# A change to a kernel

A Trainium2 kernel in raw Bass. Each change is traced through the code before it is run; then its result is given, and at the end why.

## The inputs

From the reference program:

~~~python
D_MODEL = 1024
BATCH = 1
SEQ = 256
DEPTH = 2
GRID_W = 64
CTX_LEN = 256
HEAD_DIM = 64
N_HEADS_TOTAL = D_MODEL // HEAD_DIM
A_HEADS = N_HEADS_TOTAL // 2
A_KV_HEADS = A_HEADS // 4
A_REP = A_HEADS // A_KV_HEADS
B_HEADS = N_HEADS_TOTAL // 4
C_HEADS = N_HEADS_TOTAL // 4
DIFF_DIM = HEAD_DIM // 2
WIN_H_MAX = 8
WIN_W = 16
Q_BLOCK = 128
FFN_DIM = ((8 * D_MODEL // 3 + 127) // 128) * 128
ROPE_THETA = 10000.0
EPS = 1e-6
IN_SIZES = (A_HEADS * HEAD_DIM, A_KV_HEADS * HEAD_DIM, A_KV_HEADS * HEAD_DIM,
            B_HEADS * HEAD_DIM, B_HEADS * HEAD_DIM, B_HEADS * HEAD_DIM,
            C_HEADS * HEAD_DIM, C_HEADS * HEAD_DIM, C_HEADS * HEAD_DIM)
IN_COLS = A_HEADS * HEAD_DIM + 2 * A_KV_HEADS * HEAD_DIM + 3 * B_HEADS * HEAD_DIM + 3 * C_HEADS * HEAD_DIM
MLA_HEADS = 8
QK_NOPE = 64
QK_ROPE = 32
V_HEAD = 64
Q_LORA = 256
KV_LORA = 256
ATTN_BLOCK = 128
SC_GROUPS = 8
SC_WIDTH = 512
SC_K = 3
CF_GROUPS = 8
CF_WIDTH = 512
CF_K = 31
GM_GROUPS = 4
def setup_inputs(seed=0):
    out = dict(first_inputs(seed))
    for name, value in second_inputs(seed + 1).items():
        if name != "x":
            out[name + "_2"] = value
    return out
def setup_inputs(seed=0):
    import zlib
    import numpy as np
    out = dict(_drawn_inputs(seed))
    spreads = {}
    factors = {'g_norm1': 8.0,
     'gq_a': 8.0,
     'gk_a': 8.0,
     'gq_b': 8.0,
     'gk_b': 8.0,
     'rpb_b': 24.377,
     'gq_c': 8.0,
     'gk_c': 8.0,
     'lambda_q1': 7.835,
     'lambda_k1': 6.635,
     'lambda_q2': 7.388,
     'lambda_k2': 3.907,
     'g_subln': 25.608,
     'g_norm2': 6.571,
     'conv_b': 7.327,
     'mla_q_norm_2': 24.17,
     'mla_kv_norm_2': 17.554,
     'cf_conv_b_2': 26.256,
     'cf_ln_b_2': 49.32,
     'gm_ln_b_2': 44.264,
     'gm_bs_2': 43.08,
     'gate_b_2': 51.872,
     'sc_conv_w_2': 4.088,
     'w_o_sc_2': 4.105,
     'cf_conv_w_2': 7.263,
     'cf_ln_g_2': 8.0,
     'w_o_cf_2': 6.704,
     'gm_ln_g_2': 8.0,
     'gm_ws_2': 6.24,
     'norm_mix_post_2': 8.0,
     'norm_ffn_pre_2': 8.0,
     'norm_ffn_post_2': 8.0}
    for name, (base, spread) in spreads.items():
        noise = np.random.default_rng([zlib.crc32(name.encode()), seed]).standard_normal(out[name].shape)
        drawn = base * np.exp(spread * noise) if base else spread * noise
        out[name] = __import__('jax').numpy.asarray(drawn.astype(out[name].dtype))
    for name, factor in factors.items():
        out[name] = (out[name] * factor).astype(out[name].dtype)
    return out
~~~

## The kernel

This version passes the check below. Parts that the changes do not touch are left out, as marked.

~~~python
import math
from contextlib import ExitStack
import concourse.bass as bass
from concourse import mybir
F32 = mybir.dt.float32
I32 = mybir.dt.int32
F32R = mybir.dt.float32r
ALU = mybir.AluOpType
ACT = mybir.ActivationFunctionType
AX = mybir.AxisListType.X
DEPTH = 2
SLOT = 2048
NRAW = 3
NSPLIT = 2
FT = 22
EPS = 1e-6
TILES = ["ka", "qa0", "qa1", "qa2", "qa3", "qb0", "qb1", "kb0", "kb1", "qc0", "qc1", "kc0", "kc1"]
KTILES = ["ka", "kb0", "kb1", "kc0", "kc1"]
# ... lines 19 to 21 left out
NROW = 34
# ... lines 23 to 29 left out
    par, n = {"c": (0, 16)}, 16
# ... lines 31 to 39 left out
class Tick:
    def __init__(self, sem, value):
        self.sem, self.value = sem, value
class Queue:
    def __init__(self, sem):
        self.sem, self.count, self.items, self.met = sem, 0, [], {}
    def wait(self, *ticks):
        for t in ticks:
# ... lines 48 to 51 left out
            elif self.met.get(id(t.sem), 0) < t.value:
                self.met[id(t.sem)] = t.value
                self.items.append(lambda e, t=t: e.wait_ge(t.sem, t.value))
    def do(self, fn, *ticks, inc=True):
        self.wait(*ticks)
        if not inc:
            self.items.append(fn)
            return None
        self.count += 1
        self.items.append(lambda e: fn(e).then_inc(self.sem, 1))
        return Tick(self.sem, self.count)
    def dma(self, fn, sem, value, *ticks):
        self.wait(*ticks)
        self.items.append(lambda e: fn(e).then_inc(sem, 16))
        return Tick(sem, value)
    def now(self):
        return Tick(self.sem, self.count)
class Buf:
    def __init__(self, ap):
        self.ap, self.free = ap, []
class Ring:
    def __init__(self, aps):
        self.bufs, self.n = [Buf(a) for a in aps], 0
    def take(self):
        b = self.bufs[self.n % len(self.bufs)]
        self.n += 1
# ... lines 78 to 87 stand in the diff
    ctx = ExitStack()
    with ctx:
        def sb(name, n, dt=F32):
            return ctx.enter_context(nc.sbuf_tensor(name, [128, n], dt))
        def sem(name):
            return ctx.enter_context(nc.semaphore(name))
        pe, act, dve, pool, sp = (Queue(sem(n)) for n in ("s_pe", "s_act", "s_dve", "s_pool", "s_sp"))
        XT = sb("XT", 2 * 8 * 256)[:].rearrange("p (s k n) -> p s k n", s=2, k=8)
        XB = [sb("X0", 4096, F32R), sb("X1", 4096, F32R)]
        R = sb("R", 13944)
        RAW = sb("RAW", NRAW * SLOT)
        WH = sb("WH", NSPLIT * SLOT, F32R)
        WL = sb("WL", NSPLIT * SLOT, F32R)
# ... lines 101 to 103 left out
        TMP = sb("TMP", 8 * 256)
        PB = sb("PB", 6 * 512)
        PTB = sb("PTB", 4 * 512)
        SM = sb("SM", 1100)
        RST = sb("RST", 512)
        RST2 = sb("RST2", 512)
        banks = [ctx.enter_context(nc.psum_tensor(f"ps{i}", [128, 512], F32))[:] for i in range(8)]
        PS, PT, LONG = Ring(banks[0:4]), Ring(banks[4:6]), Ring(banks[6:8])
        tmp = Ring([TMP[:, i * 256:(i + 1) * 256] for i in range(8)])
        pbuf = Ring([PB[:, i * 512:(i + 1) * 512] for i in range(4)])
        pbuf2 = Ring([PB[:, i * 512:(i + 1) * 512] for i in range(4, 6)])
        ptbuf = Ring([PTB[:, i * 512:(i + 1) * 512] for i in range(4)])
        stat = Ring([SM[:, i * 8:(i + 1) * 8] for i in range(16)])
        rst = [Buf(RST[:, 0:256]), Buf(RST[:, 256:512])]
        rst2 = [Buf(RST2[:, 0:256]), Buf(RST2[:, 256:512])]
        class Pair:
            def __init__(self, hi, lo):
                self.hi, self.lo = hi, lo
            def __getitem__(self, key):
                return Pair(self.hi[key], self.lo[key])
        X = [Pair(*(b[:, 2048 * i:2048 * i + 2048].rearrange("p (k n) -> p k n", k=8) for i in range(2))) for b in XB]
        actr = Ring([Pair(XB[1][:, 512 * i:512 * i + 256], XB[1][:, 512 * i + 256:512 * i + 512]) for i in range(8)])
# ... lines 126 to 128 left out
        def par(name, l=None):
            o, n = PAR[name if l is None else (name, l)]
            return PARS[:, o:o + n]
        ident, ones, eps = con("ident"), con("ones"), con("eps")
        sel = con("sel").rearrange("p (t r) -> p t r", t=13)
        selT = con("selT").rearrange("p (t r) -> p t r", t=13)
# ... lines 135 to 142 stand in the diff
        t_big = [None]
        def load_big(i, *waits):
            t_big[0] = act.dma(lambda e: e.dma_start(BIG[:], big_d[i]), s_big, 16 * (i + 1), *waits)
        load_big(0)
        def a_act(out, in_, f, *waits, **kw):
            return act.do(lambda e: e.activation(out, in_, f, **kw), *waits)
        def v_stt(out, a, s, b, o0, o1, *waits):
            return dve.do(lambda e: e.scalar_tensor_tensor(out=out, in0=a, scalar=s, in1=b, op0=o0, op1=o1), *waits)
        def v_tt(out, a, b, op, *waits, q=None):
            if q is pool:
                waits += (pool.now(),)
            return (q or dve).do(lambda e: e.tensor_tensor(out, a, b, op), *waits)
        def v_ts(out, a, s1, s2, o0, o1, *waits, q=None):
            if o1 is None:
                return (q or dve).do(lambda e: e.tensor_scalar(out, a, s1, None, o0), *waits)
            return (q or dve).do(lambda e: e.tensor_scalar(out, a, s1, s2, o0, o1), *waits)
        def v_copy(out, a, *waits, q=None):
            if q is pool:
                waits += (pool.now(),)
            return (q or dve).do(lambda e: e.tensor_copy(out, a), *waits)
        def v_rec(out, a, *waits):
            return dve.do(lambda e: e.reciprocal(out, a), *waits)
        def split(src, to, t, *waits):
            t1 = a_act(to.hi, src, ACT.Copy, t, *waits)
            t2 = v_tt(to.lo, src, to.hi.bitcast(F32), ALU.subtract, t1)
            return [t1, t2]
        class Weights:
            def __init__(self):
                self.n = self.loaded = self.ahead = 0
                self.t_raw, self.raw_free = [], {}
                self.order = {c: i for i, c in enumerate(c for c, w in enumerate(widths) if w[1])}
                self.parts, self.part_free = {}, {}
# ... lines 175 to 183 left out
            def split(self, i):
                o = self.order[i]
                if i in self.parts or (o >= NSPLIT and o - NSPLIT not in self.part_free):
                    return
                self.load()
                w, s, q = widths[i][0], i % NRAW, o % NSPLIT
                to = Pair(WH[:, q * SLOT:q * SLOT + w], WL[:, q * SLOT:q * SLOT + w])
                self.parts[i] = (to, split(RAW[:, s * SLOT:s * SLOT + w], to, self.t_raw[i], self.part_free.get(o - NSPLIT)))
                self.raw_free[i] = self.parts[i][1]
# ... lines 193 to 205 left out
            def release(self, i, tick):
                self.part_free[self.order[i]] = tick
                self.load()
            def next_raw(self):
# ... lines 210 to 215 stand in the diff
                self.raw_free[i] = tick
                self.load()
# ... lines 218 to 233 stand in the diff
                self.bank = LONG.take()
                self.tick = None
            def add(self, ap, *waits):
                b = tmp.take()
                t = a_act(b.ap, ap, ACT.Square, *waits, b.free)
                b.free = [t]
                self.pend.append((b, t))
                return t
            def flush(self, keep=0):
                while len(self.pend) > keep:
                    b, t = self.pend.pop(0)
                    i = self.i
                    self.i += 1
                    self.tick = pe.do(lambda e, b=b, i=i: e.matmul(self.bank.ap[:, 0:256], ones, b.ap,
                                                                   start=i == 0, stop=i == self.total - 1),
                                      t, self.bank.free if i == 0 else None, t_con)
                    b.free = [self.tick]
            def rstd(self, size, out):
                self.flush()
                t = a_act(out.ap, self.bank.ap[:, 0:256], ACT.Sqrt, self.tick, out.free, scale=1.0 / size, bias=eps)
                self.bank.free = [t]
                return v_rec(out.ap, out.ap, t)
        def attend(units, between=None):
# ... lines 257 to 313 left out
            for i in range(n + 2):
                if i < n:
                    state[i] = [[softmax(units[i], s) for s in units[i]["subs"]]]
                if 1 <= i <= n:
                    state[i - 1].append(turn(units[i - 1], state[i - 1][0]))
                if i >= 2:
                    ts.append(values(units[i - 2], state[i - 2][1]))
# ... lines 321 to 327 stand in the diff
        LAM = SM[:, 264:272]
        SUBG = SM[:, 272:273]
        LP = SM[:, 288:320]
        QT = R[:, 0:4096].rearrange("p (t n) -> p t n", t=8)
        PK = R[:, 4096:11264].rearrange("p (t n) -> p t n", t=14)
        V = R[:, 11264:13824].rearrange("p (t n) -> p t n", t=4)
        KRAW = [b[:, 0:1280].rearrange("p (t n) -> p t n", t=5) for b in (PTB, PB)]
        COT = RST2[:].rearrange("p (t n) -> p t n", t=2)
        QTILES = [t for t in TILES if t[0] == "q"]
# ... lines 337 to 372 stand in the diff
                b = tmp.take()
                t = v_stt(b.ap, XT[:, st, k], AB[:, st, k:k + 1], rst[st].ap, ALU.mult, ALU.mult, t_r, t_a, b.free)
                sh_k = MOD[:, st, 8 * sh + k:8 * sh + k + 1]
# ... lines 376 to 385 stand in the diff
            def fold(keep):
                while len(pend) > keep:
                    name, b, t = pend.pop(0)
                    i = TILES.index(name)
                    tt = pe.do(lambda e, i=i, b=b, name=name: e.matmul(comp.ap[0:NROW, 0:256], sel[:, i, :], b.ap, start=name == names[0],
                                                                     stop=name == names[-1]),
                               t, comp.free if name == names[0] else None, t_con)
                    b.free = [tt]
                    raw["sum"] = tt
            t_v = None
            nt = len(names)
            cols = slice(256 * st, 256 * st + 256)
            for c in range((nt + 5) // 2):
                w, i, t_w = W.next()
                w = view(w, 8)
                for half in range(2):
                    j = 2 * c + half
                    if j < nt:
# ... lines 404 to 410 stand in the diff
                        o = QT[:, QTILES.index(name), cols] if name[0] == "q" else KRAW[st][:, KTILES.index(name), :]
                        t2 = a_act(o, bank.ap[:, 0:256], ACT.Copy, before)
                        bank.free = [t2]
# ... lines 414 to 419 stand in the diff
                    vo = (0, 128, 384)[p]
                    for tt in range(2):
# ... lines 422 to 436 stand in the diff
            names, r, cols = raw["names"], rst2[st], slice(256 * st, 256 * st + 256)
            scaled = {}
            for i in range(len(names) + 1):
                if i < len(names):
# ... lines 441 to 447 stand in the diff
                    turned = st == 0 and kind != "b"
                    src = QT[:, QTILES.index(name), cols] if name[0] == "q" else KRAW[st][:, KTILES.index(name), :]
                    if name[0] == "q" or turned:
                        t = v_stt(src, src, g, bank.ap[:, 0:256], ALU.mult, ALU.mult, t, raw[name], t_g)
# ... lines 452 to 459 left out
                if j >= 0 and st == 0 and names[j][1] != "b":
# ... lines 461 to 469 left out
                    if name[0] == "q":
                        t = v_tt(src, src, b.ap, ALU.add, t1, t2)
                    else:
                        f = FIRST[kind] + (128 // d) * int(name[2:] or 0)
                        for x in range(128 // d):
# ... lines 475 to 484 stand in the diff
                    w = view(w, 8)
                    bk = []
# ... lines 487 to 496 stand in the diff
                        a, t_a = tiles.pop(2 * j + kk)
                        for m in range(8):
                            first = j == 0 and kk == 0
                            t = lin(accb[m // 2].ap[:, 256 * (m % 2):256 * (m % 2) + 256],
                                    [(w[:, kk, 128 * m:128 * m + 128], a.ap)], t_w, t_a, accb[m // 2].free if first else None,
                                    start=first and m % 2 == 0, stop=j == FT // 2 - 1 and kk == 1, open_bank=True)
                        a.free = [t]
# ... lines 504 to 525 stand in the diff
                t = v_tt(LP, lam[:, 2 * i, :], lam[:, 2 * i + 1, :], ALU.mult, dve.now())
                t = dve.do(lambda e, i=i: e.tensor_reduce(LAM[:, i:i + 1], LP, AX, ALU.add), t)
            t = a_act(LAM[:, 2:4], LAM[:, 0:2], ACT.Exp, t)
# ... lines 529 to 562 stand in the diff
                        u = dict(nk=nk, ready=ready, qt=qt, ob=ob, done=keep(tile), neg=LAM[:, 5:6], subs=[])
                        for half in range(2):
                            if tile < 4:
                                ks, vo = [half], 64 * half
                            elif tile < 6:
                                h = 2 * (tile - 4) + half
                                ks, vo = [2 + h], 128 + 64 * h
                            else:
                                h = 2 * (tile - 6) + half
                                ks, vo = [6 + 2 * h, 7 + 2 * h], 384 + 64 * h
                            sub = dict(qk=[(q, PK[:, x, k0:k0 + nk]) for x in ks], v=[V[:, j, vo:vo + 64] for j in vt])
                            if tile in (4, 5) and st == 0:
                                sub["bias"], u["bias_t"] = bias[:, qt, h, :], t_bias
                            u["subs"].append(sub)
# ... lines 577 to 656 stand in the diff
        SCY = R[:, 2048:3072].rearrange("p (h n) -> p h n", h=4)
        V2 = R[:, 4096:5120].rearrange("p (h n) -> p h n", h=2)
        CQ = R[:, 5120:5632].rearrange("p (h n) -> p h n", h=2)
# ... lines 660 to 670 left out
        S = [Pair(*(XB[1][:, 2048 * i + 1024 * j:2048 * i + 1024 * j + 1024].rearrange("p (k n) -> p k n", k=4) for j in range(2)))
             for i in range(2)]
# ... lines 673 to 688 left out
        def rope2(ap, t):
# ... lines 690 to 692 left out
            t1 = v_tt(b.ap[pr], bank.ap[pr, 0:256], sinM, ALU.mult, t, b.free, t_rope)
            bank.free = [t1]
            t2 = v_tt(ap, ap, cosM, ALU.mult, t, t_rope, q=pool)
            t3 = v_tt(ap, ap, b.ap[pr], ALU.add, t1, t2)
# ... lines 697 to 713 stand in the diff
            return a_act(Y8[:, m], ap, ACT.Copy)
        def post_add(t_r, g, t_y, nxt):
            r = rst[0]
# ... lines 717 to 735 left out
        for l in range(DEPTH):
            phase = [pe.now(), act.now(), dve.now(), pool.now()]
            t_h = norm2(t_r[0], par("pre", l))
            t_pad = pool.do(lambda e: e.memset(R[:, 9216:10360], 0.0), phase)
            lows = []
            for i, (C, name) in enumerate(((CQ, "qn"), (CKV, "kvn"))):
                w, n, t_w = W.next()
# ... lines 743 to 749 stand in the diff
                W.release(n, t)
                lows.append((C, name, rst2[i], sq, t_c))
            w, n, t_w = W.next()
# ... lines 753 to 981 left out
            src, t_m = [], []
            free_h = pe.now()
            for m in range(8):
                src.append(S[1][:, m] if m < 4 else H[:, m])
                t_m.append(split(MG[:, m], src[m], t_mg[m], free_h))
            ss = SquareSum(8)
            for c in range(4):
# ... lines 989 to 995 stand in the diff
                W.release(n, t)
            t_n = ss.rstd(1024, rst[0])
            ss = SquareSum(8)
            post_add(t_n, par("post", l), t_y, ss)
            t_h = norm2(ss.rstd(1024, rst[0]), par("fpre", l))
# ... lines 1001 to 1038 left out
def lay_weights(a):
    import numpy as np
    out, widths = [], []
    def put(w, split=True):
        k, cols = w.shape[0] // 128, w.shape[1]
# ... lines 1044 to 1047 left out
    def cols(w, split=True, n=256):
        for c in range(w.shape[1] // n):
            put(w[:, n * c:n * c + n], split)
# ... lines 1051 to 1059 left out
    heads = [h for t in range(4) for h in (t, t + 4)]
    turn = np.concatenate([np.arange(64 * h, 64 * h + 64) for h in heads])
    for l in range(DEPTH):
        w = a["w_in"][l]
# ... lines 1064 to 1078 stand in the diff
        put(w[:, 0:256])
        put(w[:, 256:512])
        put(np.concatenate([np.zeros((1024, 64), np.float32), w[:, 512:544]], 1))
        sb_, sc_, sx, ca, cg, gu, gv, gates = (w[:, o:o + n] for o, n in (
# ... lines 1083 to 1100 left out
    PAR, n, _, _ = offsets()
# ... lines 1102 to 1144 left out
    _, _, CON, n = offsets()
    c = np.zeros((128, n), np.float32)
    def put(name, v, rows=slice(None)):
# ... lines 1148 to 1153 left out
    sel, selT = np.zeros((128, 13, NROW)), np.zeros((128, 13, 128))
# ... lines 1155 to 1165 left out
        half = d // 2
# ... lines 1167 to 1172 left out
    lo = np.clip(q - 8, 0, 48)
# ... lines 1174 to 1184 left out
    weights, widths = lay_weights(a)
# ... lines 1186 to 1198 left out
~~~

## The check

Each version is built for the chip and then run in the instruction-level simulator with its race detector on. The run must end, and the outputs must be finite and agree with the reference within bounds. A version can fail by a data race, a semaphore race, a deadlock, NaN or inf, wrong values, a read of memory that it has not written, or a refusal by the build. The simulator fills memory that was never written with NaN and refuses most reads of bytes that still belong to an earlier tile.

## Change 1, to the kernel above

~~~diff
--- before.py
+++ after.py
@@ -78,10 +78,9 @@
         return b
 FFN = []
 for _j in range(0, FT, 2):
+    FFN += [("up", _j), ("up", _j + 1)]
     if _j:
-        FFN += [("up", _j), ("down", _j // 2 - 1), ("up", _j + 1)]
-    else:
-        FFN += [("up", 0), ("up", 1)]
+        FFN.append(("down", _j // 2 - 1))
 FFN.append(("down", FT // 2 - 1))
 def build(nc, w_d, par_d, con_d, big_d, x_d, pos_d, out_d, widths):
     PAR, npar, CON, ncon = offsets()
@@ -135,8 +134,7 @@
         s_con, s_par, s_x, s_c, s_pos, s_big, s_out = (sem(n) for n in ("s_con", "s_par", "s_x", "s_c", "s_pos", "s_big", "s_out"))
         s_w = [sem(f"s_w{i}") for i in range(NRAW)]
         t_par = act.dma(lambda e: e.dma_start(PARS[:], par_d), s_par, 16)
-        t_x = [act.dma(lambda e, i=i: e.dma_start(XT[:, i], x_d[:, i]), s, 16) for i, s in ((1, s_c), (0, s_x))]
-        t_x.reverse()
+        t_x = [act.dma(lambda e, i=i: e.dma_start(XT[:, i], x_d[:, i]), s, 16) for i, s in ((0, s_x), (1, s_c))]
         t_con = act.dma(lambda e: e.dma_start(CONS[:], con_d), s_con, 16)
         posb = SM[64:96, 836:1092].bitcast(I32)
         t_pos = act.dma(lambda e: e.dma_start(posb, pos_d), s_pos, 16)
@@ -210,6 +208,8 @@
                 i = self.n
                 self.n += 1
                 self.load()
+                if i + 1 < len(widths) and widths[i + 1][1] and self.loaded > i + 1:
+                    self.split(i + 1)
                 s = i % NRAW
                 return RAW[:, s * SLOT:s * SLOT + widths[i][0]], i, self.t_raw[i]
             def release_raw(self, i, tick):
@@ -218,16 +218,17 @@
         W = Weights()
         def view(p, k):
             return Pair(*(a.rearrange("p (k n) -> p k n", k=k) for a in (p.hi, p.lo)))
-        def group(out, pairs, *waits, start=True, stop=True, open_bank=False):
+        def group(out, pairs, *waits, at=None, start=True, stop=True, open_bank=False):
             n = len(pairs)
             t = None
             for i, (a, b) in enumerate(pairs):
                 t = pe.do(lambda e, a=a, b=b, i=i: e.matmul(out, a, b, start=start and i == 0, stop=stop and i == n - 1,
                                                            skip_group_check=open_bank),
-                          *(waits if i == 0 else ()), inc=i == n - 1)
+                          waits if i == 0 else None, at[i] if at else None, inc=i == n - 1)
             return t
-        def lin(out, pairs, *waits, **kw):
-            return group(out, [x for a, b in pairs for x in ((a.hi, b.hi), (a.hi, b.lo), (a.lo, b.hi))], *waits, **kw)
+        def lin(out, pairs, *waits, at=None, **kw):
+            return group(out, [x for a, b in pairs for x in ((a.hi, b.hi), (a.hi, b.lo), (a.lo, b.hi))], *waits,
+                         at=[t for t in at for _ in range(3)] if at else None, **kw)
         class SquareSum:
             def __init__(self, total):
                 self.total, self.i, self.pend = total, 0, []
@@ -321,7 +322,7 @@
                 if between is not None:
                     between()
             return ts
-        MOD = SM[:, 128:128 + 96].rearrange("p (s j) -> p s j", s=2)
+        MODS = [SM[:, o:o + 96].rearrange("p (s j) -> p s j", s=2) for o in (128, 320)]
         AB = SM[:, 224:224 + 16].rearrange("p (s k) -> p s k", s=2)
         SC = SM[:, 240:256].rearrange("p (k s) -> p k s", s=2)
         GS = SM[:, 256:264]
@@ -337,36 +338,42 @@
         FIRST = {"a": 0, "b": 2, "c": 6}
         t_silu = a_act(SC, par("c").rearrange("p (k s) -> p k s", s=2), ACT.Silu, t_par)
         t_pk = pool.do(lambda e: e.memset(R[:, 4096:11264], 0.0))
-        def ada(l, j0, j1, *waits):
-            to = LONG.take()
-            pend = []
-            def turn():
-                c, b, t = pend.pop(0)
+        t_z2 = pool.do(lambda e: e.memset(RST2[:], 0.0))
+        rows = Ring([SM[:, o:o + 256] for o in (420, 676)])
+        class Modulation:
+            def __init__(self):
+                self.pend, self.tick = None, {}
+                self.todo = [(l, c) for l in range(DEPTH) for c in range(24)]
+            def turn(self):
+                if self.pend is None:
+                    return
+                l, c, b, t = self.pend
+                self.pend = None
+                bank = PS.take()
                 for h in range(2):
-                    o = 2 * (2 * c + h - j0)
-                    tt = pe.do(lambda e, b=b, h=h, o=o: e.transpose(to.ap[:, o:o + 2], b.ap[0:2, 128 * h:128 * h + 128], ident[0:2, 0:2]),
-                               t, to.free if 2 * c + h == j0 else None, t_con)
-                b.free = [tt]
-                return tt
-            for c in range(j0 // 2, j1 // 2):
+                    t = pe.do(lambda e, b=b, h=h, o=bank: e.transpose(o.ap[:, 2 * h:2 * h + 2], b.ap[0:2, 128 * h:128 * h + 128],
+                                                                    ident[0:2, 0:2]), t, bank.free, t_con)
+                b.free = [t]
+                src = bank.ap[:, 0:4].rearrange("p (j s) -> p j s", s=2)
+                for st in range(2):
+                    t2 = v_tt(MODS[l % 2][:, st, 2 * c:2 * c + 2], src[:, :, st], par("b_ada", l)[:, 2 * c:2 * c + 2], ALU.add, t, t_par)
+                bank.free = [t2]
+                self.tick[l] = t2
+            def step(self):
+                l, c = self.todo.pop(0)
                 ap, i, t_w = W.next_raw()
                 w = ap.rearrange("p (k n) -> p k n", k=8)
                 bank = PS.take()
                 t = group(bank.ap[0:2, 0:256], [(SC[:, k, :], w[:, k, :]) for k in range(8)], t_w, t_silu, bank.free)
                 W.release_raw(i, t)
-                b = tmp.take()
+                self.turn()
+                b = rows.take()
                 t = v_copy(b.ap[0:2, :], bank.ap[0:2, 0:256], t, b.free)
                 bank.free = [t]
-                pend.append((c, b, t))
-                if len(pend) > 1:
-                    turn()
-            t = turn()
-            for st in range(2):
-                src = to.ap[:, 0:2 * (j1 - j0)].rearrange("p (j s) -> p j s", s=2)[:, :, st]
-                t2 = v_tt(MOD[:, st, j0:j1], src, par("b_ada", l)[:, j0:j1], ALU.add, t, t_par, *waits)
-            to.free = [t2]
-            return t2
-        def modulate(st, g, sh, sc, to, t_mod, t_r, *waits):
+                self.pend = (l, c, b, t)
+        ada = Modulation()
+        def modulate(l, st, g, sh, sc, to, t_r, *waits):
+            MOD, t_mod = MODS[l % 2], ada.tick[l]
             t_a = v_stt(AB[:, st, :], MOD[:, st, 8 * sc:8 * sc + 8], 1.0, g, ALU.add, ALU.mult, t_mod, t_par)
             out = []
             for k in range(8):
@@ -376,10 +383,10 @@
                 t1 = a_act(to.hi[:, k], b.ap, ACT.Identity, t, t_mod, *waits, bias=sh_k)
                 t2 = v_stt(to.lo[:, k], b.ap, sh_k, to.hi[:, k].bitcast(F32), ALU.add, ALU.subtract, t1)
                 b.free = [t2]
-                out += [t1, t2]
+                out.append([t1, t2])
             rst[st].free = [t]
-            return [t1, t2]
-        def project(l, st, src, t_h, before):
+            return out
+        def project(l, st, src, t_h, before, between):
             names = TILES if l < DEPTH - 1 or st == 0 else KTILES
             comp = LONG.take()
             raw, pend = {}, []
@@ -404,7 +411,7 @@
                         name = names[j]
                         bank = PS.take()
                         t = lin(bank.ap[:, 0:256], [(w[:, k, half * 128:half * 128 + 128], src[:, k, :]) for k in range(8)],
-                                t_w, t_h, bank.free)
+                                t_w, bank.free, at=t_h)
                         b = tmp.take()
                         t1 = a_act(b.ap, bank.ap[:, 0:256], ACT.Square, t, b.free)
                         b.free = [t1]
@@ -414,6 +421,7 @@
                         raw[name] = t2
                         pend.append((name, b, t1))
                         fold(1)
+                        between()
                 p = c - (nt - 1) // 2
                 if p >= 0:
                     lo = 128 if p == 0 else 0
@@ -422,15 +430,17 @@
                         bank = PS.take()
                         nv = 256 - lo
                         t = lin(bank.ap[:, 0:nv], [(src[:, k, 128 * tt:128 * tt + 128], w[:, k, lo:256]) for k in range(8)],
-                                t_w, t_h, bank.free)
+                                t_w, bank.free)
                         t_v = v_copy(V[:, 2 * st + tt, vo:vo + nv], bank.ap[:, 0:nv], t, before)
                         bank.free = [t_v]
-                    fold(0)
+                        if p == 0 and tt == 0:
+                            fold(0)
+                            r = rst2[st]
+                            t1 = a_act(r.ap[0:NROW], comp.ap[0:NROW, 0:256], ACT.Sqrt, raw["sum"], r.free, t_z2, bias=eps[0:NROW, :])
+                            comp.free = [t1]
+                            raw["rstd"] = v_rec(r.ap[0:NROW], r.ap[0:NROW], t1)
+                        between()
                 W.release(i, t)
-            r = rst2[st]
-            t = a_act(r.ap[0:NROW], comp.ap[0:NROW, 0:256], ACT.Sqrt, raw["sum"], r.free, bias=eps[0:NROW, :])
-            comp.free = [t]
-            raw["rstd"] = v_rec(r.ap[0:NROW], r.ap[0:NROW], t)
             raw["v"], raw["names"] = t_v, names
             return raw
         def norm_qk(st, raw, gain, t_g):
@@ -441,7 +451,7 @@
                     name = names[i]
                     kind, d = name[1], 32 if name[1] == "c" else 64
                     bank = PS.take()
-                    t = pe.do(lambda e, i=TILES.index(name), b=bank: e.matmul(b.ap[:, 0:256], selT[0:NROW, i, :], r.ap[0:NROW],
+                    t = pe.do(lambda e, i=TILES.index(name), b=bank: e.matmul(b.ap[:, 0:256], selT[:, i, :], r.ap,
                                                                            start=True, stop=True), raw["rstd"], bank.free)
                     r.free = [t]
                     g = gain[name[0:2]]
@@ -475,10 +485,10 @@
                             ro = slice(d * x, d * x + d)
                             t = v_tt(PK[ro, f + x, cols], src[ro], b.ap[ro], ALU.add, t1, t2, t_pk)
                     b.free = [t]
-            return dve.now()
+                yield
         accb = [LONG.bufs[0], LONG.bufs[1], PT.bufs[0], PT.bufs[1]]
-        def feed_forward(src, t_h, gate):
-            tiles, t_acc = {}, None
+        def feed_forward(src, t_h, gate, early=None, late=None):
+            tiles, t_acc, ups = {}, None, 0
             for kind, j in FFN:
                 w, i, t_w = W.next()
                 if kind == "up":
@@ -487,10 +497,15 @@
                     for half in range(2):
                         bank = PS.take()
                         t = lin(bank.ap[:, 0:256], [(w[:, k, half * 128:half * 128 + 128], src[:, k, :]) for k in range(8)],
-                                t_w, t_h, bank.free)
+                                t_w, bank.free, at=t_h)
                         bk.append((bank, t))
                     a = actr.take()
                     tiles[j] = (a, gate(j, bk, a.ap, a.free))
+                    ups += 1
+                    if ups == 2 and early is not None:
+                        early()
+                    if ups == FT and late is not None:
+                        late()
                 else:
                     w = view(w, 2)
                     for kk in range(2):
@@ -504,22 +519,29 @@
                 W.release(i, t)
                 t_acc = t
             return t_acc
-        def residual(st, m, ap, t, gt, t_mod):
-            return v_stt(XT[:, st, m], ap, MOD[:, st, 8 * gt + m:8 * gt + m + 1], XT[:, st, m], ALU.mult, ALU.add, t, t_mod)
+        def residual(l, st, m, ap, t, gt):
+            return v_stt(XT[:, st, m], ap, MODS[l % 2][:, st, 8 * gt + m:8 * gt + m + 1], XT[:, st, m], ALU.mult, ALU.add, t, ada.tick[l])
         t_r = [None, None]
-        for st in (1, 0):
-            ss = SquareSum(8)
-            for k in range(8):
-                ss.add(XT[:, st, k], t_x[st])
-                ss.flush(keep=1)
-            t_r[st] = ss.rstd(1024, rst[st])
-        phase = []
+        for c in range(8):
+            ada.step()
+            if c in (3, 5):
+                st = (c - 3) // 2
+                ss = SquareSum(8)
+                for k in range(8):
+                    ss.add(XT[:, st, k], t_x[st])
+                    ss.flush(keep=1)
+                t_r[st] = ss.rstd(1024, rst[st])
+        ada.turn()
+        t_h0 = modulate(0, 0, par("g1", 0), 0, 1, X[0], t_r[0])
+        ss_c = None
+        before = None
+        ada_n = {(0, 0): 16, (0, 1): 12, (1, 0): 12}
         for l in range(DEPTH):
             streams = (0, 1) if l < DEPTH - 1 else (0,)
             lam_init = 0.8 - 0.6 * math.exp(-0.3 * l)
             for i, (name, s) in enumerate([("gka", 1.0), ("gqa", 0.125), ("gqb", 0.125), ("gkb", 1.0),
                                            ("gqc", 32.0 ** -0.5), ("gkc", 1.0)]):
-                t_g = v_ts(GS[:, i:i + 1], par(name, l), s, None, ALU.mult, None, t_par, phase)
+                t_g = v_ts(GS[:, i:i + 1], par(name, l), s, None, ALU.mult, None, t_par, before)
             gain = {name: GS[:, i:i + 1] for i, name in enumerate(["ka", "qa", "qb", "kb", "qc", "kc"])}
             lam = par("lam", l).rearrange("p (v d) -> p v d", v=4)
             for i in range(2):
@@ -529,34 +551,68 @@
             t = v_tt(LAM[:, 4:5], LAM[:, 3:4], LAM[:, 2:3], ALU.subtract, t)
             t_lam = v_ts(LAM[:, 5:6], LAM[:, 4:5], -lam_init, None, ALU.add, None, t)
             t_sub = v_ts(SUBG, par("gsub", l), 1.0 - lam_init, None, ALU.mult, None, t_par)
-            t_mod = ada(l, 0, 16, phase)
-            before = [pe.now(), act.now(), dve.now(), pool.now()]
-            t_h = {st: modulate(st, par("g1", l), 0, 1, X[st], t_mod, t_r[st], before) for st in (1, 0)}
-            raw = {st: project(l, st, X[st], t_h[st], before) for st in (1, 0)}
-            t_qk = [norm_qk(1, raw[1], gain, t_g)]
-            t_mod = ada(l, 16, 48)
-            t_qk.append(norm_qk(0, raw[0], gain, t_g))
-            ready = t_qk + [raw[0]["v"], raw[1]["v"]]
+            calls = [0]
+            t_hc = []
+            def second_stream():
+                calls[0] += 1
+                if calls[0] == 2:
+                    if ss_c is not None:
+                        t_r[1] = ss_c.rstd(1024, rst[1])
+                    t_hc.extend(modulate(l, 1, par("g1", l), 0, 1, X[1], t_r[1], pe.now()))
+            raw = [project(l, 0, X[0], t_h0, before, second_stream)]
+            steps = norm_qk(0, raw[0], gain, t_g)
+            raw.append(project(l, 1, X[1], t_hc, before, lambda: next(steps, None)))
+            for _ in steps:
+                pass
+            for n, _ in enumerate(norm_qk(1, raw[1], gain, t_g)):
+                if ada_n[l, 0] and n % 2 == 1:
+                    ada_n[l, 0] -= 1
+                    ada.step()
+            ready = [dve.now(), raw[0]["v"], raw[1]["v"]]
             bias = BIG[:].rearrange("p (t h n) -> p t h n", t=2, h=4)
             for qt in range(2):
                 for h in range(4):
                     t_bias = v_tt(bias[:, qt, h, :], bias[:, qt, h, :], con("mask"), ALU.add, t_big[0], t_con, q=pool)
+            t_at, t_cot = {}, None
             for st in streams:
                 k0, nk = (0, 512) if st == 0 else (256, 256)
                 vt = range(k0 // 128, 4)
-                free_x = [pe.now()]
+                free_x = pe.now()
+                at = t_at[st] = [None] * 8
+                raw_t = [None, None]
                 units = []
                 def keep(tile):
                     def done(bank, t):
-                        t = split(bank.ap[:, 0:256], X[0][:, tile, :], t, free_x)
-                        bank.free = t
-                        return t
+                        bank.free = at[tile] = split(bank.ap[:, 0:256], X[st][:, tile, :], t, free_x)
                     def raw_c(bank, t):
-                        t = a_act(COT[:, tile - 6, :], bank.ap[:, 0:256], ACT.Copy, t)
-                        bank.free = [t]
-                        return [t]
+                        raw_t[tile - 6] = a_act(COT[:, tile - 6, :], bank.ap[:, 0:256], ACT.Copy, t, t_cot)
+                        bank.free = [raw_t[tile - 6]]
                     return done if tile < 6 else raw_c
-                for tile in range(8):
+                def c_norm():
+                    bank = PS.take()
+                    for j in range(2):
+                        b = tmp.take()
+                        t = a_act(b.ap, COT[:, j, :], ACT.Square, raw_t[j], b.free)
+                        t = pe.do(lambda e, j=j, b=b, o=bank: e.matmul(o.ap[0:4, 0:256], sel[:, j, 0:4], b.ap,
+                                                                    start=j == 0, stop=j == 1), t, bank.free if j == 0 else None)
+                        b.free = [t]
+                    r = rst[st]
+                    t = a_act(r.ap[0:4], bank.ap[0:4, 0:256], ACT.Sqrt, t, r.free, bias=eps[0:4, :])
+                    bank.free = [t]
+                    return v_rec(r.ap[0:4], r.ap[0:4], t)
+                def c_scale(t):
+                    r = rst[st]
+                    for j in range(2):
+                        bank = PS.take()
+                        t3 = pe.do(lambda e, j=j, b=bank, r=r: e.matmul(b.ap[:, 0:256], selT[0:4, j, :], r.ap[0:4], start=True, stop=True),
+                                   t, bank.free)
+                        b = tmp.take()
+                        t4 = v_stt(b.ap, COT[:, j, :], SUBG, bank.ap[:, 0:256], ALU.mult, ALU.mult, t3, t_sub, b.free)
+                        bank.free = [t4]
+                        b.free = at[6 + j] = split(b.ap, X[st][:, 6 + j, :], t4, free_x)
+                    r.free = [t3]
+                    return t4
+                for tile in (6, 7, 0, 1, 2, 3, 4, 5):
                     ob = []
                     for qt in range(2):
                         q = QT[:, tile, 256 * st + 128 * qt:256 * st + 128 * qt + 128]
@@ -577,80 +633,99 @@
                         if tile >= 6:
                             u["ready"] = ready + [t_lam]
                         units.append(u)
-                t_o = attend(units)
+                calls = [0]
+                t_n = []
+                def fill():
+                    calls[0] += 1
+                    if calls[0] == 8:
+                        t_n.append(c_norm())
+                    if calls[0] == 9:
+                        t_n.append(c_scale(t_n[0]))
+                    if ada_n[l, st]:
+                        ada_n[l, st] -= 1
+                        ada.step()
+                attend(units, fill)
+                t_cot = t_n[1]
+                rst2[0].free, rst2[1].free = [t_cot], [t_cot]
                 if st == 0:
                     load_big(l + 1, dve.now())
-                bank = LONG.take()
-                for j in range(2):
-                    b = tmp.take()
-                    t = a_act(b.ap, COT[:, j, :], ACT.Square, t_o, b.free)
-                    t = pe.do(lambda e, j=j, b=b, o=bank: e.matmul(o.ap[0:4, 0:256], sel[:, j, 0:4], b.ap,
-                                                                start=j == 0, stop=j == 1), t, bank.free if j == 0 else None)
-                    b.free = [t]
-                r = rst[st]
-                t = a_act(r.ap[0:4], bank.ap[0:4, 0:256], ACT.Sqrt, t, r.free, bias=eps[0:4, :])
-                bank.free = [t]
-                t = v_rec(r.ap[0:4], r.ap[0:4], t)
-                t_c = []
-                for j in range(2):
-                    bank = PS.take()
-                    t3 = pe.do(lambda e, j=j, b=bank, r=r: e.matmul(b.ap[:, 0:256], selT[0:4, j, :], r.ap[0:4], start=True, stop=True),
-                               t, bank.free)
-                    b = tmp.take()
-                    t4 = v_stt(b.ap, COT[:, j, :], SUBG, bank.ap[:, 0:256], ALU.mult, ALU.mult, t3, t_sub, b.free)
-                    bank.free = [t4]
-                    b.free = split(b.ap, X[0][:, 6 + j, :], t4, free_x)
-                    t_c += b.free
-                r.free = [t3]
-                rst2[0].free, rst2[1].free = [t4], [t4]
+            ada.turn()
+            before = [pe.now(), act.now(), dve.now(), pool.now()]
+            def out_project(st, hook=None):
                 ss = SquareSum(8)
+                order = [6, 7, 0, 1, 2, 3, 4, 5]
                 for c in range(4):
                     w, i, t_w = W.next()
                     w = view(w, 8)
                     for half in range(2):
                         bank = PS.take()
-                        t = lin(bank.ap[:, 0:256], [(w[:, k, half * 128:half * 128 + 128], X[0][:, k, :]) for k in range(8)],
-                                t_w, t_o, t_c, bank.free)
+                        t = lin(bank.ap[:, 0:256], [(w[:, k, half * 128:half * 128 + 128], X[st][:, k, :]) for k in order],
+                                t_w, bank.free, at=[t_at[st][k] for k in order])
                         m = 2 * c + half
-                        t2 = residual(st, m, bank.ap[:, 0:256], t, 2, t_mod)
+                        t2 = residual(l, st, m, bank.ap[:, 0:256], t, 2)
                         bank.free = [t2]
                         ss.flush()
                         ss.add(XT[:, st, m], t2)
+                        if m == 0 and hook is not None:
+                            hook()
                     W.release(i, t)
+                return ss, t
+            t_h2 = [None, None]
+            def norm_to(st, ss, free):
                 t_r[st] = ss.rstd(1024, rst[st])
-                t_h = modulate(st, par("g2", l), 3, 4, X[0], t_mod, t_r[st], pe.now())
-                cw = par("cw", l).rearrange("p (w j) -> p w j", w=3)
-                cb = par("cb", l)
-                def conv_gate(j, bk, to, free):
-                    res = []
-                    for half, (bank, t) in enumerate(bk):
-                        jj = j + FT * half
-                        b = tmp.take()
-                        y = bank.ap[:, 0:256]
-                        t = a_act(b.ap, y, ACT.Identity, t, b.free, scale=cw[:, 1, jj:jj + 1], bias=cb[:, jj:jj + 1])
-                        t = v_stt(b.ap[:, 1:256], y[:, 0:255], cw[:, 0, jj:jj + 1], b.ap[:, 1:256], ALU.mult, ALU.add, t)
-                        t = v_stt(b.ap[:, 0:255], y[:, 1:256], cw[:, 2, jj:jj + 1], b.ap[:, 0:255], ALU.mult, ALU.add, t)
-                        bank.free = [t]
-                        res.append((b, t))
-                    (bu, tu), (bg, tg) = res
-                    t = a_act(bg.ap, bg.ap, ACT.Silu, tg)
-                    t = v_tt(bg.ap, bg.ap, bu.ap, ALU.mult, t, tu, q=pool)
-                    t1 = v_copy(to.hi, bg.ap, t, free, q=pool)
-                    t2 = v_tt(to.lo, bg.ap, to.hi.bitcast(F32), ALU.subtract, t1, q=pool)
-                    bu.free, bg.free = [t2], [t2]
-                    return [t1, t2]
-                for b in actr.bufs:
-                    b.free = [pe.now()]
-                t = feed_forward(X[0], t_h, conv_gate)
+                t_h2[st] = modulate(l, st, par("g2", l), 3, 4, X[0], t_r[st], free)
+            sums = {}
+            sums[0], t_w0 = out_project(0)
+            if len(streams) == 2:
+                sums[1], t = out_project(1, lambda: norm_to(0, sums[0], t_w0))
+                t_r[1] = sums[1].rstd(1024, rst[1])
+            else:
+                norm_to(0, sums[0], t_w0)
+            cw = par("cw", l).rearrange("p (w j) -> p w j", w=3)
+            cb = par("cb", l)
+            def conv_gate(j, bk, to, free):
+                res = []
+                for half, (bank, t) in enumerate(bk):
+                    jj = j + FT * half
+                    b = tmp.take()
+                    y = bank.ap[:, 0:256]
+                    t = a_act(b.ap, y, ACT.Identity, t, b.free, scale=cw[:, 1, jj:jj + 1], bias=cb[:, jj:jj + 1])
+                    t = v_stt(b.ap[:, 1:256], y[:, 0:255], cw[:, 0, jj:jj + 1], b.ap[:, 1:256], ALU.mult, ALU.add, t)
+                    t = v_stt(b.ap[:, 0:255], y[:, 1:256], cw[:, 2, jj:jj + 1], b.ap[:, 0:255], ALU.mult, ALU.add, t)
+                    bank.free = [t]
+                    res.append((b, t))
+                (bu, tu), (bg, tg) = res
+                t = a_act(bg.ap, bg.ap, ACT.Silu, tg)
+                t = v_tt(bg.ap, bg.ap, bu.ap, ALU.mult, t, tu, q=pool)
+                t1 = v_copy(to.hi, bg.ap, t, free, q=pool)
+                t2 = v_tt(to.lo, bg.ap, to.hi.bitcast(F32), ALU.subtract, t1, q=pool)
+                bu.free, bg.free = [t2], [t2]
+                return [t1, t2]
+            def add_ffn(st, t):
                 ss = SquareSum(8)
                 for m in range(8):
-                    t2 = residual(st, m, accb[m // 2].ap[:, 256 * (m % 2):256 * (m % 2) + 256], t, 5, t_mod)
+                    t2 = residual(l, st, m, accb[m // 2].ap[:, 256 * (m % 2):256 * (m % 2) + 256], t, 5)
                     accb[m // 2].free = [t2]
                     ss.add(XT[:, st, m], t2)
-                    if m >= 3:
-                        ss.flush(keep=1)
-                t_r[st] = ss.rstd(1024, rst[st])
-            phase = [pe.now(), act.now(), dve.now(), pool.now()]
+                return ss
+            for b in actr.bufs:
+                b.free = [pe.now()]
+            if len(streams) == 2:
+                t = feed_forward(X[0], t_h2[0], conv_gate,
+                                 late=lambda: t_h2.__setitem__(1, modulate(l, 1, par("g2", l), 3, 4, X[0], t_r[1], pe.now())))
+                ss = add_ffn(0, t)
+                def done_x():
+                    t_r[0] = ss.rstd(1024, rst[0])
+                def next_x():
+                    t_h2[0] = modulate(l + 1, 0, par("g1", l + 1), 0, 1, X[0], t_r[0], pe.now())
+                t = feed_forward(X[0], t_h2[1], conv_gate, done_x, next_x)
+                t_h0 = t_h2[0]
+                ss_c = add_ffn(1, t)
+            else:
+                t = feed_forward(X[0], t_h2[0], conv_gate)
+                ss = add_ffn(0, t)
+                t_r[0] = ss.rstd(1024, rst[0])
+        phase = [pe.now(), act.now(), dve.now(), pool.now()]
         Q2 = R[:, 0:2048].rearrange("p (h n) -> p h n", h=8)
         MG = Q2
         K2 = R[:, 2048:4096].rearrange("p (h n) -> p h n", h=8)
@@ -697,17 +772,18 @@
             b.free = [t3]
             return t3
         def norm2(t_r, g):
-            r, free = rst[0], pe.now()
+            r, free, out = rst[0], pe.now(), []
             for k in range(8):
                 b = tmp.take()
                 t = v_stt(b.ap, X2[:, k], g[:, k:k + 1], r.ap, ALU.mult, ALU.mult, t_r, t_par, b.free)
                 b.free = split(b.ap, H[:, k], t, free)
+                out.append(b.free)
             r.free = [t]
-            return b.free
-        def tile(w, half, *waits, src=None, ks=range(8)):
+            return out
+        def tile(w, half, *waits, src=None, at=None, ks=range(8)):
             src = src or [H[:, k] for k in range(8)]
             bank = PS.take()
-            t = lin(bank.ap[:, 0:256], [(w[:, k, half * 128:half * 128 + 128], src[k]) for k in ks], bank.free, *waits)
+            t = lin(bank.ap[:, 0:256], [(w[:, k, half * 128:half * 128 + 128], src[k]) for k in ks], bank.free, *waits, at=at)
             return bank, t
         def post(m, ap, t, ss):
             ss.add(ap, t)
@@ -743,7 +819,7 @@
                 w = view(w, 8)
                 sq = SquareSum(2)
                 for half in range(2):
-                    bank, t = tile(w, half, t_w, t_h)
+                    bank, t = tile(w, half, t_w, at=t_h)
                     sq.add(bank.ap[:, 0:256], t)
                     t_c = a_act(C[:, half], bank.ap[:, 0:256], ACT.Copy, phase)
                     bank.free = [t_c]
@@ -989,7 +1065,7 @@
                 w, n, t_w = W.next()
                 w = view(w, 8)
                 for half in range(2):
-                    bank, t = tile(w, half, t_w, t_m, src=src)
+                    bank, t = tile(w, half, t_w, src=src, at=t_m)
                     ss.flush()
                     t_y = post(2 * c + half, bank.ap[:, 0:256], t, ss)
                     bank.free = [t_y]
@@ -1064,15 +1140,20 @@
         qa, ka, va = w[:, turn], w[:, 512:640], w[:, 640:768]
         qb, kb, vb = (w[:, 768 + 256 * i:1024 + 256 * i] for i in range(3))
         qc, kc, vc = (w[:, 1536 + 256 * i:1792 + 256 * i] for i in range(3))
-        cols(a["w_ada"][l][:, :2048], False)
-        if l < DEPTH - 1:
-            cols(np.concatenate([ka, qa, qb, kb, qc, kc, va, vb, vc], 1))
+        every = np.concatenate([ka, qa, qb, kb, qc, kc, va, vb, vc], 1)
+        if l == 0:
+            cols(a["w_ada"][0][:, :2048], False)
+        cols(every)
+        cols(every if l < DEPTH - 1 else np.concatenate([ka, kb, kc, va, vb, vc], 1))
+        if l == 0:
+            cols(a["w_ada"][0][:, 2048:], False)
+            cols(a["w_ada"][1][:, :3072], False)
         else:
-            cols(np.concatenate([ka, kb, kc, va, vb, vc], 1))
-        cols(np.concatenate([ka, qa, qb, kb, qc, kc, va, vb, vc], 1))
-        cols(a["w_ada"][l][:, 2048:], False)
-        for _ in range(2 if l < DEPTH - 1 else 1):
+            cols(a["w_ada"][1][:, 3072:], False)
+        both = range(2 if l < DEPTH - 1 else 1)
+        for _ in both:
             cols(np.concatenate([a["w_out"][l][turn], a["w_out"][l][512:]], 0))
+        for _ in both:
             ffn(a["w_up"][l][:, :128 * FT], a["w_up"][l][:, 128 * FT:], a["w_down"][l])
     for l in range(DEPTH):
         w = a["w_in_2"][l]
~~~

### Trace

1. The diff, hunk by hunk.
 - FFN: order becomes up, up, down.
 - t_x: DMAs into XT are reordered on s_x and s_c.
 - `next_raw`: may split part i+1 early into WH/WL.
 - `group`/`lin`/`tile`: per-operand waits through `at`.
 - `MODS`: SM 128:224 and 320:416. `rows`: SM 420:676 and 676:932.
 - `Modulation` replaces `ada`, using PS banks. `t_z2` zeroes RST2.
 - `modulate` returns one pair of ticks per k.
 - `project` gains `between`. The rstd moves inside the V part.
 - `norm_qk` becomes a generator and reads 128 rows of selT and RST2.
 - `feed_forward` gains `early`/`late`. `residual` takes l.
 - Main loop: stream 1's modulation, the c normalisation and the ada steps are interleaved. `out_project` gets a hook. `add_ffn` no longer flushes.
 - norm2 and its users take tick lists. The weight order in `lay_weights` changes.

2. SM space. MODS[1] ends at 416, rows begin at 420 and end at 932, and LP is 288:320. posb is SM[64:96, 836:1092], which shares columns 836:932 with the second row buffer. `step` and `turn` touch only partitions 0:2 there, while posb is at 64:96. No bytes are shared. 932 is below 1100.

3. Weight order. Layer 0: 8 ada blocks, two projections, then 16+12 ada blocks, two outs, two ffns. Code: 8 steps at the start, then `ada_n` 16 for (0,0) and 12 for (0,1). Of the 16, `norm_qk(1)` with n odd takes some and `fill` takes the rest. norm_qk has 13 names, so 14 yields and 7 steps. The remaining 9 fit in 18 fill calls. Layer 1 has 12 left: w_ada[1] 3072 columns onward is 3072/256 = 12. Totals are 8+28+12 = 48. This closes.

4. selT and RST2 on 128 rows. Does an unwritten row reach the PE? `t_z2` zeroes RST2, and the Sqrt waits on t_z2 before rstd, on which the matmul waits. In layer 1 rows 34 and up hold finite COT data against selT rows. `selT` is built from `np.zeros((128, 13, 128))`, and its fill is left out; the old code read only rows 0:34. The rewrite waits on `rst2[..].free = [t_cot]`. No fault is shown.

5. c_norm timing. Tiles 6 and 7 are units 0 to 3, and values for unit 3 is emitted at i = 5. The eighth fill call is i = 7, assuming one call per trip. raw_t[0] and raw_t[1] are set by then. COT for stream 1 waits on t_cot. This closes.

6. tmp buffers held across the new callbacks. `tmp` has 8 buffers, and `take` returns `self.bufs[self.n % len(self.bufs)]` with no look at pending readers. Protection is only `b.free`, as it stands when the next writer is emitted. In `project`: `b.free = [t1]` (the ACT Square), then `pend.append((name, b, t1))`, `fold(1)`, then the new `between()`. The PE tick replaces b.free only inside fold.

7. Layer 0, stream 0. Tile j=0 ("ka") takes slot s-1. `fold(1)` keeps it and between call 1 does nothing. Tile j=1 ("qa0") takes slot s. `fold(1)` emits ka's matmul and qa0 stays pending in slot s with free = [Square tick]. Call 2 runs `second_stream`. ss_c is None, so `modulate(l, 1, ...)` runs, with eight `tmp.take()`: s+1, s+2, ..., s+7, and for k=7 slot s again. Of the accesses to slot s, `v_stt(b.ap, XT..., b.free)` waits only for the Square, then DVE overwrites slot s. Tile j=2 later emits fold(1) for qa0: the PE reads slot s and waits for `t` = the Square tick, comp.free no longer applying. Is the pair ordered by another wait? The DVE write never waits for that PE tick, which is emitted later. The PE read does not name the DVE write. Only t_w of block c=1 could carry a later DVE tick. Whether that part was split before modulate is decided in left-out lines. If it was, the two are unordered; if not, the PE certainly sums stream 1 data instead of qa0's square.

8. A second place where t_w cannot interfere: the hook. In `out_project(1, ...)` at m=0: `ss.flush()` is empty and `ss.add(XT[:, 1, 0], t2)` takes slot s with free = [Square]. Then `hook()` calls `norm_to(0, ...)`. sums[0] flushes its own last square and modulate takes s+1..s+8, the eighth being s. At m=1, in the same weight block (c=0, half=1), lin waits for t_w (already met), its bank's free and `at` ticks, all from before the hook. `ss.flush()` then has the PE read slot s waiting only for the Square. Its residual t2 is not among the waits. The DVE write for k=7 waits for t_r[0] and the Square. Neither side waits for the other, so PE read and DVE write of the same TMP bytes are unordered.

9. The early hook. `add_ffn(0)` makes eight adds and no flush, so all eight slots are pending. The next `feed_forward` runs gate(0) and gate(1), taking four slots, before `early()` at ups == 2 flushes. ACT Identity, DVE and Pool rewrite four of the pending squares. The flush waits only for old Square ticks, so gate(1)'s writes are unordered with the PE reads. ss_c repeats this in layer 1: two project squares come before `ss_c.rstd`.

10. Do PS banks suffer likewise? Each printed callback runs after bank.free is set. `step` holds one bank while `turn` takes and releases another. No collision is shown. In feed_forward, accb includes both LONG banks, but down 0 comes after early(), and its first matmul waits on the accb free ticks.

11. Weighing. The tmp reuse occurs in both layers and several times. Steps 8 and 9 are unordered PE reads against DVE, ACT and Pool writes on every schedule, with no wait between them. Wrong sums of squares would follow as well, but the race detector meets the unordered pair first. The forecast is a data race on TMP.

Verdict before the run: it fails with a data race (chance of passing: 4 in 100).

### Result

The version failed with a data race.

~~~text
RaceCondition: Single-core race (core 0)
WRITE(TMP) without proper synchronization with prior op READ(TMP) which is PE instruction #170, but this WRITE is only synchronized with PE instructions through #145.
Prior Instruction I-1287 :  PE Matmult wait:S[s_act]>=33 out=[dt.float32@ps6_set:[[512, 34], [1, 256]]] in=[dt.float32@TMP_set+256:[[2048, 128], [1, 256]], dt.float32@CONS_set+290:[[3805, 128], [1, 34]]] start_tensor_calc=False stop_tensor_calc=False tile_size=(128, 64) tile_position=(0, 0)  update:S[s_pe]++1
Current Instruction I-22054 : DVE TensorScalarPtr out=[dt.float32@TMP_set+256:[[2048, 128], [1, 256]]] in=[dt.float32@XT_set+3840:[[4096, 128], [1, 256]], dt.float32@SM_set+239:[[1100, 128], [1, 1]], dt.float32@RST_set+256:[[512, 128], [1, 256]]] op0=AluOpType.mult reverse0=False op1=AluOpType.mult reverse1=False apply_transpose=False is_tensor_scalar_addr=False is_scalar_tensor_tensor=True is_tensor_tensor_scan=False negate_second_output=False  update:S[s_dve]++1
~~~

## Trying a fix

Step 7 holds: PE #170 reads qa0's square at TMP+256; the DVE write takes XT+3840 (stream 1, k=7), SM+239 and RST+256, synchronized only through #145. PE reads must be emitted before slots recur, also in steps 8 and 9.

~~~diff
--- before.py
+++ after.py
@@ -421,5 +421,5 @@
                         raw[name] = t2
                         pend.append((name, b, t1))
-                        fold(1)
+                        fold(0)
                         between()
                 p = c - (nt - 1) // 2
@@ -665,8 +665,8 @@
                         t2 = residual(l, st, m, bank.ap[:, 0:256], t, 2)
                         bank.free = [t2]
+                        if m == 0 and hook is not None:
+                            hook()
                         ss.flush()
                         ss.add(XT[:, st, m], t2)
-                        if m == 0 and hook is not None:
-                            hook()
                     W.release(i, t)
                 return ss, t
@@ -708,4 +708,6 @@
                     accb[m // 2].free = [t2]
                     ss.add(XT[:, st, m], t2)
+                    if m >= 3:
+                        ss.flush(keep=1)
                 return ss
             for b in actr.bufs:
~~~

Each square's PE tick now enters `b.free` before `modulate` wraps the ring. `add_ffn` leaves one square; four gate takes or two project takes precede its flush, fewer than eight. The flush starts at m=3, when both LONG banks carry their last residual ticks, so the sum cannot overwrite unread accumulators. The remaining risk is a hidden fault in left-out parts of `attend`, `norm_qk` or the weight loader, which lowers the chance moderately. Chance of passing: 77 in 100.

The patched version passed the check.

The run confirms that the three hunks together clear the race; no hunk was tested alone, and the patched version was not run on a chip. The first and the third emit the readers before the reuse; the second moves `hook()` ahead of the square's `take`. `fold(0)` orders more than needed: it gives up the one-tile deferral of `fold(1)` at every tile, and `add_ffn` defers one square instead of eight. The callbacks themselves stay. The printed lines show no further place to mend.

## Why change 1 failed

The rule comes from the code: `take` looks at no reader, and `free` lists only accesses already emitted. Before the change, `modulate` finished before `project`, and between one square's `take` and its `fold` stood only the next tile's `take`.

A chip can be harmed. The Trainium skill's architecture page calls unsynchronised access to the same memory a real hazard. If DVE wrote first, qa0's sum of squares would be wrong (not run).

The trace in hindsight. The forecast was right, by the reported cause.

Step 7 left open whether `t_w` orders the pair, since those lines are left out. The result settles that the pair is unordered; step 11 did not rest on it. Steps 8 and 9 are wrong that the flush waits for Square ticks only: a sum's first matmul also waits for `self.bank.free` and `t_con`. Those ticks were emitted before the reuse, so the conclusion of both steps stands. Step 4 left the filling of `selT` open; the patched version keeps the full-row read, and the check passes with it.

The second places, steps 8 and 9, were not reported in the failing run. The patched version has neither: `hook()` runs before the new square is taken, and the one square that `add_ffn` leaves is flushed before its slot comes round again.

To carry over. Count every further take from a ring between a buffer's own `take` and the emission of its last reader, inside a callback or outside it. If the count reaches the ring size, the buffer is rewritten before `free` lists that reader. `free` lists only the accesses emitted so far.
